# A change to a kernel

A Trainium2 kernel in raw Bass. Each change is traced through the code before it is run; then its result is given, and at the end why.

## The inputs

From the reference program:

~~~python
D_MODEL = 1024
BATCH = 1
SEQ = 256
DEPTH = 2
D_MIX = D_MODEL
D_GROUP = D_MIX // 4
HEAD_DIM = 64
RET_HEADS = D_GROUP // HEAD_DIM
ML_HEADS = D_GROUP // HEAD_DIM
CHUNK = 128
S5_CH = 16
S5_GROUPS = D_GROUP // S5_CH
S5_STATE = 64
HY_ORDER = 2
HY_EMB = 33
HY_BANDS = (HY_EMB - 1) // 2
HY_FFN = 64
HY_FAST_DECAY = 0.3
HY_SLOW_DECAY = 1.5
HY_TARGET = 1e-2
SHORT_CONV = 3
D_FF = 2816
N_EXPERTS = 8
TOP_K = 2
D_FF_EXPERT = 3584
ROPE_BASE = 10000.0
EPS = 1e-5
DN_ALPHA = (2 * DEPTH) ** 0.25
DN_BETA = (8 * DEPTH) ** -0.25
N_DENSE = (DEPTH + 1) // 2
N_MOE = DEPTH // 2
RET_COLS = 4 * D_GROUP
S5_COLS = D_GROUP
HY_COLS = (HY_ORDER + 1) * D_GROUP
ML_COLS = 4 * D_GROUP + 4 * ML_HEADS
D_IN = RET_COLS + S5_COLS + HY_COLS + ML_COLS
kernel_name = "hybrid_parallel_heads_encoder"
~~~

The reference program's inputs, by name, type and shape:

~~~text
x: float32 [1, 256, 1024]
ln_in_w: float32 [1024]
ln_in_b: float32 [1024]
w_in: float32 [2, 1024, 3088]
w_out: float32 [2, 1024, 1024]
ret_gn_w: float32 [2, 256]
s5_a_re: float32 [2, 2, 16, 64]
s5_a_im: float32 [2, 2, 16, 64]
s5_log_dt: float32 [2, 2, 16]
s5_b_re: float32 [2, 16, 64, 16]
s5_b_im: float32 [2, 16, 64, 16]
s5_c_re: float32 [2, 2, 16, 16, 64]
s5_c_im: float32 [2, 2, 16, 16, 64]
s5_d: float32 [2, 256]
s5_w_glu: float32 [2, 256, 256]
hy_conv_w: float32 [2, 3, 768]
hy_conv_b: float32 [2, 768]
hy_w1: float32 [2, 33, 64]
hy_b1: float32 [2, 64]
hy_w2: float32 [2, 64, 64]
hy_b2: float32 [2, 64]
hy_w3: float32 [2, 64, 1024]
hy_freq: float32 [2, 64]
hy_bias: float32 [2, 2, 256]
ml_conv_w: float32 [2, 3, 512]
ml_conv_b: float32 [2, 512]
ml_gate_b: float32 [2, 4, 4]
ml_gn_w: float32 [2, 256]
ln1_w: float32 [2, 1024]
ln1_b: float32 [2, 1024]
ln2_w: float32 [2, 1024]
ln2_b: float32 [2, 1024]
ffn_w1: float32 [1, 1024, 2816]
ffn_w3: float32 [1, 1024, 2816]
ffn_w2: float32 [1, 2816, 1024]
moe_router: float32 [1, 1024, 8]
moe_w1: float32 [1, 8, 1024, 3584]
moe_w3: float32 [1, 8, 1024, 3584]
moe_w2: float32 [1, 8, 3584, 1024]
~~~

## The kernel

This version passes the check below. Parts that the changes do not touch are left out, as marked.

~~~python
import math
from contextlib import ExitStack
import numpy as np
import concourse.bass as bass
from concourse import mybir
F32 = mybir.dt.float32
F32R = mybir.dt.float32r
I32 = mybir.dt.int32
ALU = mybir.AluOpType
ACT = mybir.ActivationFunctionType
AX = mybir.AxisListType
P = 128
D = 1024
L = 256
TT = L // P
KT = D // P
# ... lines 17 to 23 left out
D_FFE = 3584
NE = 8
EPS = 1e-5
ALPHA = (2 * DEPTH) ** 0.25
FC = 256
NC_FF = D_FF // FC
NC_E = D_FFE // FC
SLOTS = 4
SLOT = 3 * KT * FC
WIN_COLS = SLOT // KT
RING_MIX = 6
# ... lines 35 to 40 stand in the diff
INV2PI = 1.0 / (2.0 * math.pi)
NEG = -1.0e30
def columns(sizes):
    at, out = 0, {}
    for name, n in sizes:
        out[name] = (at, at + n)
        at += n
    return out, at
CONST, CONST_W = columns([
    ("decay", H * 3 * P), ("dft_c", 512), ("dft_s", 512), ("idft_c", 512), ("idft_s", 512),
    ("window", 512), ("rot_c", 128), ("rot_s", 128), ("mask_fw", P), ("mask_bw", P), ("before", P),
    ("iota", P), ("ident", P), ("ones", P), ("pos", 2 * L), ("pick", H * P),
    ("m0", 2), ("nm0", 2), ("halfpi", 1), ("lower", NE * NE)])
PAR, PAR_W = columns([
# ... lines 55 to 57 left out
    ("gate_w", KT * 16), ("gate_b", 16), ("router", KT * NE)])
def trunk(nc, x, ln, const, par, w_in, w_out, ffn, moe, tab, out):
    ctx = ExitStack()
    with ctx:
# ... lines 62 to 66 left out
        def sem(name):
            return ctx.enter_context(nc.semaphore(name))
# ... lines 69 to 72 left out
        ring = [sb(f"ring{i}", [P, SLOT]) for i in range(SLOTS)]
        h = sb("h", [P, TT, D])
        lnb = sb("lnb", [P, 2 * D])
        cst = sb("cst", [P, CONST_W])
        pr = sb("pr", [P, PAR_W])
        hT = sb("hT", [P, KT, L])
# ... lines 79 to 81 left out
        cv = sb("cv", [P, 10, L])
        yT = sb("yT", [P, KT, L])
        spec = sb("spec", [P, 2, TT, 512])
        sc = sb("sc", [P, 2048])
        small = sb("small", [P, 360])
        over = sb("over", [P, 8], I32)
        def over_sb(name, under, first, shape):
            return nc.alloc_sbuf_tensor_at(name, shape, F32R, offset=place_of[under] + 4 * first)
        ff_w2 = [over_sb(f"ff_w2_{n}", "lnb", i * D, [P, D]) for i, n in enumerate(("hi", "lo"))]
# ... lines 91 to 96 stand in the diff
            return cst[0:rows, a:b]
        def W(name, rows=P):
            a, b = PAR[name]
            return pr[0:rows, a:b]
        ident = K("ident")
        decay = K("decay").rearrange("p (h j) -> p h j", h=H)
        dft = [K(n).rearrange("p (t f) -> p t f", t=TT) for n in ("dft_c", "dft_s")]
# ... lines 104 to 106 left out
        z_feat = cst[64:97, CONST["pick"][0]:CONST["pick"][0] + L]
        w1_feat = pr[64:97, PAR["hy_w12"][0]:PAR["hy_w12"][1]]
# ... lines 109 to 117 left out
        st = sc[:, 512:1536].rearrange("p (b m n) -> p b m n", b=2, m=2)
        ztm = sc[:, 0:512].rearrange("p (t c) -> p t c", t=TT)
# ... lines 120 to 128 left out
        onerow = sc[0:H, 1792:2048]
        wmask = hTf[:, 0:1024].rearrange("p (q d b n) -> p q d b n", q=2, d=2, b=2)
        wml = sc[:, 256:1792].rearrange("p (q b n) -> p q b n", q=2, b=6)
        def borrowed(l):
            return [ring[(l * G_MIX1 + RING_MIX + i) % SLOTS] for i in range(2)]
# ... lines 134 to 141 left out
        s5y = sc[:, 0:512].rearrange("p (t c) -> p t c", t=TT)
        s5z = sc[:, 512:1024].rearrange("p (t n) -> p t n", t=2)
        s5s = sc[:, 1024:1536].rearrange("p (t n) -> p t n", t=2)
        cvf = cv[:, :, :].rearrange("p t n -> p (t n)")
        yTf = yT[:, :, :].rearrange("p k n -> p (k n)")
        tst = yTf.rearrange("p (b s m) -> p b s m", b=2, s=2)
        spec_half = [spec[:, s].rearrange("p t n -> p (t n)") for s in range(2)]
        work = [sc[:, :], cvf]
# ... lines 150 to 153 left out
        rnorm_ = [lnf[:, 1536:2048], cvf[:, 2048:2560]]
        fx_ = [[a[0:64, i * 256:(i + 1) * 256] for i in range(4)] for a in work]
        tfr_ = [sc[:, 1024:1536], uT[:, :, :].rearrange("p t n -> p (t n)")]
        ct_s = [[a[:, i * 512:(i + 1) * 512].rearrange("p (j c) -> p j c", c=32) for i in range(4)]
                for a in (sc, yTf)]
# ... lines 159 to 174 left out
        comb = vo[:, 160:192].rearrange("p (t e) -> p t e", t=2)
        cmp1 = vo[:, 192:320].rearrange("p (t a b) -> p t a b", t=2, a=8)
        cmp2 = vo[:, 320:448].rearrange("p (t a b) -> p t a b", t=2, a=8)
        rt1 = vo[:, 448:456]
        sil = [sc[:, i * 256:(i + 1) * 256] for i in range(2)]
        mid = sc[:, 512:768]
        onehot = sc[:, 1024:1280].rearrange("p (t s) -> p t s", t=2)
# ... lines 182 to 188 stand in the diff
        freed = sem("ring_freed")
        dch, ach, pch = sem("dve_chain"), sem("act_chain"), sem("pool_chain")
        ln_var, ln_rstd, h_ready, ht_ps, ht_ready = (
            sem("ln_var"), sem("ln_rstd"), sem("h_ready"), sem("ht_transposed"), sem("ht_ready"))
        mix_ready = sem("residual_psum")
        init = sem("init_done")
        f_mm, f_red, f_sin, f_raw, f_win, f_sq, f_sum, f_sqrt, f_pm, f_spm, f_spec = (
            sem("filt_mm"), sem("filt_reduced"), sem("filt_sin"), sem("filt_raw"), sem("filt_windowed"),
            sem("filt_squared"), sem("filt_norm_sum"), sem("filt_norm_sqrt"), sem("filt_plus_minus"),
            sem("filt_spec_mm"), sem("filt_spec"))
        c_dt, c_th, c_exp, c_cos = sem("s5_dt"), sem("s5_theta"), sem("s5_abs"), sem("s5_abar")
        t_ph, t_tab = sem("tab_phase"), sem("tab_sin")
        t_st = [sem(f"tab_stored{i}") for i in range(2)]
        s_tab = sem("s5_table_in")
        pj, u_ev, cv_c, cv_ev, rot_ev, vg_ev, vo_ev, gate_ev, silqk = (
            sem("proj_psum"), sem("u_evac"), sem("conv_centre"), sem("conv_done"), sem("rotary_done"),
            sem("ret_vg_ready"), sem("ml_vo_ready"), sem("gates_ready"), sem("ml_qk_ready"))
        z_tr, z_tm, z_sp, z_pr, z_iv, z_out = (
            sem("hy_z_transposed"), sem("hy_z_tm"), sem("hy_spec_psum"), sem("hy_product"),
            sem("hy_inverse"), sem("hy_z_ready"))
        r_tr, r_qk, r_s, r_st, r_o = (
            sem("ret_qk_transposed"), sem("ret_qkT"), sem("ret_scores"), sem("ret_decayed"), sem("ret_out"))
        n_var, n_rstd, n_y, n_tr, n_ev = (
            sem("hn_var"), sem("hn_rstd"), sem("hn_out"), sem("hn_transposed"), sem("hn_evac"))
        m_gt, m_g4, m_abs, m_exp, m_ln, m_rows, m_ct, m_cols, m_em, m_sc, m_msk, m_w, m_sw, m_nd = (
            sem("ml_gates_T"), sem("ml_gate_rows"), sem("ml_abs"), sem("ml_exp"), sem("ml_log"),
            sem("ml_rows"), sem("ml_cols_T"), sem("ml_cols"), sem("ml_floor"), sem("ml_scores"),
            sem("ml_masked"), sem("ml_weights"), sem("ml_weighted"), sem("ml_num_den"))
        b_mm, b_p, b_z, b_x, b_y, b_ysb, b_tr, b_v, b_g, b_glu, b_sig, b_out = (
            sem("s5_bu"), sem("s5_products"), sem("s5_scanned"), sem("s5_rotated"),
            sem("s5_y_psum"), sem("s5_y_tm"), sem("s5_y_transposed"), sem("s5_pre_gelu"),
            sem("s5_gelu"), sem("s5_glu_psum"), sem("s5_sigmoid"), sem("s5_out"))
        d_up, d_sil, d_pr, d_mh, d_mid, d_wh, d_dn = (
            sem("ffn_up"), sem("ffn_silu"), sem("ffn_mid_f32"), sem("ffn_mid_hi"), sem("ffn_mid"),
            sem("ffn_w2_hi"), sem("ffn_down"))
# ... lines 224 to 230 stand in the diff
            sem("ex_accumulated"))
        s_out = sem("out_written")
        def slot_use(g):
            return g % SLOTS, 16 * (g // SLOTS + 1)
        def unit_evacuated(eng, l, i):
            if i == 0:
                eng.wait_ge(u_ev, l + 1)
# ... lines 238 to 251 left out
        def _(sp):
            def load_slot(g, src, n=SLOT):
                s, _ = slot_use(g)
                if g >= SLOTS:
                    sp.wait_ge(freed, g - SLOTS + 1)
                sp.dma_start(ring[s][:, 0:n], src).then_inc(loaded[s], 16)
# ... lines 258 to 261 left out
            sp.dma_start(cst[:, :], const).then_inc(s_cst, 16)
            sp.dma_start(pr[:, :], par[0]).then_inc(s_par, 16)
            sp.dma_start(h[:, :, :], x.rearrange("(t p) d -> p t d", p=P)).then_inc(s_x, 16)
            load_ln(0)
            for l in range(DEPTH):
                g0 = l * G_MIX1
                for i in range(4):
                    load_slot(g0 + i, w_in[l, i])
# ... lines 270 to 272 left out
                for i in range(2):
                    load_slot(g0 + 4 + i, w_out[l, i], KT * 512)
# ... lines 275 to 283 left out
                for i in range(2):
                    load_slot(g0 + RING_MIX + i, ffn[i] if l == 0 else moe[i])
                sp.wait_ge(n_tr, 2 * l + 2)
                load_ln(1 + 2 * l)
                if l == 0:
# ... lines 289 to 291 left out
                    sp.dma_start(pr[:, :], par[1]).then_inc(s_par, 16)
                    for i in range(2, 4):
                        load_slot(G_FF + i, ffn[i])
                    for i in range(4, NC_FF):
                        load_slot(G_FF + i, ffn[i])
            for c in range(2, 4):
                load_slot(G_MOE + c, moe[c])
            load_ln(4)
            for c in range(4, 2 * NC_E):
                load_slot(G_MOE + c, moe[c])
            def load_experts(first, g0):
                with sp.Fori(first, NE // 2) as i:
                    for c in range(2 * NC_E):
                        s, _ = slot_use(g0 + c)
                        sp.wait_ge(freed, i * (2 * NC_E) + (g0 + c - SLOTS + 1))
# ... lines 307 to 316 stand in the diff
        @block.gpsimd
        def _(po):
            nc.gpsimd.memset(mhalf, -0.5).then_inc(init, 1)
            po.wait_ge(init, 1)
            for n in range(NLN):
                if n in (1, 3):
# ... lines 323 to 329 left out
        def _(pe):
            mm, tr = nc.tensor.matmul, nc.tensor.transpose
            def transposes_of_h(n):
                for j in range(4):
                    pe.wait_ge(h_ready, 2 * n + j // 2 + 1)
                    for q in range(4):
                        k = 4 * (j % 2) + q
                        ins = tr(bank[j][:, q * P:(q + 1) * P], h[:, j // 2, k * P:(k + 1) * P], ident)
                    ins.then_inc(ht_ps, 1)
            def pre(l, k):
                fx, fsq, pm = fx_[l], fsq_[l], pm_[l]
                if k == 0:
                    pe.wait_ge(s_par, 16 * (l + 1))
                    mm(bank[6][0:64, 0:L], w1_feat, z_feat, start=True, stop=True).then_inc(f_mm, 1)
                elif k == 1:
                    pe.wait_ge(f_sin, 2 * l + 1)
                    mm(bank[7][0:64, 0:L], W("hy_w12", 64), fx[3], start=True, stop=True).then_inc(f_mm, 1)
                elif k < 6:
# ... lines 348 to 353 left out
                    mm(bank[6 + j % 2][:, :], fx[3][:, (j // 2) * P:(j // 2 + 1) * P],
                       W("hy_w3", 64)[:, (j % 2) * 512:(j % 2 + 1) * 512], start=True, stop=True).then_inc(f_raw, 1)
                elif k == 6:
                    pe.wait_ge(f_win, 4 * l + 4)
                    for t in range(TT):
                        pe.wait_ge(f_sq, 2 * l + t + 1)
                        for d in range(2):
                            ins = mm(bank[6][:, :], K("ones"), fsq[t][:, :, d, :], start=(t == 0 and d == 0),
                                     stop=(t == 1 and d == 1))
                    ins.then_inc(f_sum, 1)
                elif k < 11:
# ... lines 365 to 370 left out
                    for t in range(TT):
                        ins = mm(bank[6 + (j + 1) % 2][:, :], dft[s][:, t, ft * P:(ft + 1) * P],
                                 pm[:, s, t].rearrange("p o c -> p (o c)"), start=(t == 0), stop=(t == 1))
                    ins.then_inc(f_spm, 1)
            def project(l):
                g0 = l * G_MIX1
                pe.wait_ge(ht_ready, 8 * l + 4)
                for i in range(13):
# ... lines 379 to 381 left out
                    if i in (0, 3, 6, 8, 10):
                        s, v = slot_use(g0 + {0: 0, 3: 1, 6: 2, 8: 3, 10: 3}[i])
                        pe.wait_ge(loaded[s], v)
                    if i < 6:
                        w = ring[(g0 + i // 3) % SLOTS][:, :].rearrange("p (k n) -> p k n", k=KT)
                        for q in range(2):
                            c = (2 * (i % 3) + q) * P
                            for k in range(KT):
                                ins = mm(b[:, q * L:(q + 1) * L], w[:, k, c:c + P], hT[:, k, :],
                                         start=(k == 0), stop=(k == KT - 1))
                    elif i < 12:
                        part, t = (i - 6) // 2, i % 2
                        w2 = [ring[(g0 + 2 + j) % SLOTS][:, :].rearrange("p (k n) -> p k n", k=KT) for j in range(2)]
                        pieces = [[(0, w2[0], 0, 512)], [(0, w2[0], 512, 256), (256, w2[1], 0, 256)],
                                  [(0, w2[1], 256, 512)]][part]
                        for o, w, c, n in pieces:
                            for k in range(KT):
                                ins = mm(b[:, o:o + n], hT[:, k, t * P:(t + 1) * P], w[:, k, c:c + n],
                                         start=(k == 0), stop=(k == KT - 1))
                    else:
                        gw = W("gate_w").rearrange("p (k n) -> p k n", k=KT)
                        for t in range(TT):
                            for k in range(KT):
                                ins = mm(b[:, t * 16:(t + 1) * 16], hT[:, k, t * P:(t + 1) * P], gw[:, k, :],
                                         start=(k == 0), stop=(k == KT - 1))
# ... lines 407 to 413 left out
            def hyena_forward(l, n):
                u = 2 * l + n
                pe.wait_ge(cv_ev, 5 * l + 3) if n == 0 else pe.wait_ge(z_out, 2 * l + 1)
                for t in range(TT):
                    for c in range(2):
                        src = cv[:, c, t * P:(t + 1) * P]
                        ins = tr(bank[0][:, t * DG + c * P:t * DG + (c + 1) * P], src, ident)
                ins.then_inc(z_tr, 1)
                pe.wait_ge(z_tm, u + 1)
                for s in range(2):
                    for ft in range(2):
                        for t in range(TT):
                            ins = mm(bank[1 + s][:, ft * DG:(ft + 1) * DG], dft[s][:, t, ft * P:(ft + 1) * P],
# ... lines 427 to 500 left out
            def ml_out(l, a):
# ... lines 502 to 507 left out
                for d in range(2):
                    for t in range(TT):
# ... lines 510 to 516 left out
                        for j, (blk, m) in enumerate(parts):
                            s0, s1 = j == 0, j == len(parts) - 1
                            c = (d * 2 + t) * H + a
                            ins = mm(bank[6][:, c:c + 1], blk, ones, start=s0, stop=s1)
                if a == H - 1:
                    ins.then_inc(m_nd, 1)
            def s5_in(l, i):
# ... lines 524 to 526 left out
                for s in range(2):
                    ins = mm(bank[3][:, s * L:(s + 1) * L], s5b[r:r + 32, i // 4, s, :],
                             uT[r:r + 32, i // 4, :], start=True, stop=True)
                ins.then_inc(b_mm, 1)
            def s5_y(l, i):
                x1, x2 = s5_work(l)[1]
                pe.wait_ge(b_x, 2 * (8 * l + i + 1))
                for t in range(TT):
                    n = 0
                    for d in range(2):
                        for xs, part in ((x1[:, 0], 0), (x2[:, 1], 0), (x1[:, 1], 1), (x2[:, 0], 1)):
                            ins = mm(bank[7][:, t * DG + i * 32:t * DG + (i + 1) * 32],
# ... lines 539 to 547 left out
            def s5_transposes(l):
                pe.wait_ge(b_ysb, l + 1)
                for c in range(2):
                    for t in range(TT):
                        ins = tr(bank[5][:, c * L + t * P:c * L + (t + 1) * P], s5y[:, t, c * P:(c + 1) * P], ident)
                ins.then_inc(b_tr, 1)
            def s5_glu(l):
                pe.wait_ge(b_g, l + 1)
                wg = W("glu").rearrange("p (k n) -> p k n", k=2)
                for c in range(2):
                    for k in range(2):
                        ins = mm(bank[4][:, c * L:(c + 1) * L], wg[:, k, c * P:(c + 1) * P], s5z[:, k, :],
                                 start=(k == 0), stop=(k == 1))
                ins.then_inc(b_glu, 1)
            def out_projection(l, ks, first=False, last=False):
                g0 = l * G_MIX1 + 4
                for hf in range(2):
                    s, v = slot_use(g0 + hf)
                    if first:
                        pe.wait_ge(loaded[s], v)
                    w = ring[s][:, 0:KT * 512].rearrange("p (k n) -> p k n", k=KT)
                    for t in range(TT):
                        for k in ks:
                            ins = mm(bank[2 * t + hf][:, :], yT[:, k, t * P:(t + 1) * P], w[:, k, :],
# ... lines 572 to 624 left out
                s5_glu(l)
                pe.wait_ge(b_out, l + 1)
                out_projection(l, (2, 3), last=True)
            def dense():
                NU = 2 * NC_FF
                def up(u):
                    g = G_FF + u // 2
# ... lines 632 to 641 stand in the diff
                    pe.wait_ge(d_mid, 2 * u + 2)
                    for t in range(TT):
                        for hf in range(2):
                            for n, (i, j) in enumerate(SPLIT):
                                ins = mm(bank[2 * t + hf][:, :], ff_mid[i][:, u % 2, t * P:(t + 1) * P],
                                         ff_w2[j][:, hf * 512:(hf + 1) * 512], start=(u == 0 and n == 0),
                                         stop=(u == NU - 1 and n == 2))
                    ins.then_inc(d_dn, 1)
                pe.wait_ge(ht_ready, 8)
                for u in range(NU):
                    up(u)
                    if u:
                        down(u - 1)
                    if u < NPRE:
                        pre(1, u)
                down(NU - 1)
# ... lines 658 to 667 left out
            rw = W("router").rearrange("p (k n) -> p k n", k=KT)
            for t in range(TT):
                for k in range(KT):
                    ins = mm(bank[6][:, t * NE:(t + 1) * NE], hT[:, k, t * P:(t + 1) * P], rw[:, k, :],
                             start=(k == 0), stop=(k == KT - 1))
            ins.then_inc(q_lg, 1)
            pe.wait_ge(q_sel, 1)
            sel = rt[1]
            mm(bank[7][:, 0:NE], K("before"), sel[:, 0, :], start=True, stop=True)
            mm(bank[7][:, NE:2 * NE], K("ones"), sel[:, 0, :], start=True, stop=False)
# ... lines 678 to 694 stand in the diff
            def scatter(v, par, q0):
                if q0 == 0:
                    pe.wait_ge(e_y, v * 2 + 2)
                    pe.wait_ge(e_t, v + 1)
                for q in (q0, q0 + 1):
                    if q >= 2:
                        pe.wait_ge(e_acc, v * 4 + (q - 1))
                    mm(bank[6 + q % 2][:, :], place[par][:, (q // 2) * P:(q // 2 + 1) * P],
                       yex[:, (q % 2) * 512:(q % 2 + 1) * 512], start=True, stop=True).then_inc(e_sc, 1)
            def expert(v, n, j, loads):
# ... lines 705 to 718 stand in the diff
                    for hf in range(2):
                        for f in range(2):
                            for m, (a, b) in enumerate(SPLIT):
                                ins = mm(bank[2 * j + hf][:, :], ex_mid[a][:, c % 2, f * P:(f + 1) * P],
                                         ex_w2[b][:, f, hf * 512:(hf + 1) * 512],
# ... lines 724 to 730 stand in the diff
                        down(c - 1)
                    if c in (3, 5):
# ... lines 733 to 746 stand in the diff
                        def loads(c, j=j):
                            return i * (16 * 2 * NC_E // SLOTS) + slot_use(G_MOE + (n0 + j) * NC_E + c)[1]
                        expert(i * 2 + (v0 + j), i * 2 + (n0 + j), j, loads)
                scatter(v0 + NE, 1, 0)
                scatter(v0 + NE, 1, 2)
            all_experts(0)
            crowded = pe.value_load(over[0:1, 0:1], min_val=0, max_val=1)
# ... lines 754 to 756 left out
        def _(ac):
            act = nc.scalar.activation
            def evacuate_h(n):
                for j in range(4):
                    ac.wait_ge(ht_ps, 4 * n + j + 1)
                    k = 4 * (j % 2)
                    act(hT[:, k:k + 4, (j // 2) * P:(j // 2 + 1) * P],
                        bank[j][:, :].rearrange("p (q n) -> p q n", q=4), ACT.Copy).then_inc(ht_ready, 1)
# ... lines 765 to 798 left out
            def project(l):
                for i in range(13):
                    b = bank[i % 4]
                    if i == 0:
                        ac.wait_ge(pj, 13 * l + 1)
                        act(uT[:, :, :], b[:, :].rearrange("p (t n) -> p t n", t=2), ACT.Copy).then_inc(u_ev, 1)
                    elif i < 6:
                        ac.wait_ge(pj, 13 * l + i + 1)
                        for q in range(2):
                            t = 2 * (i - 1) + q
                            act(cv[:, t, :], b[:, q * L:(q + 1) * L], ACT.Identity,
                                scale=conv_w[:, t, 1:2], bias=conv_w[:, t, 3:4]).then_inc(cv_c, 1)
                    elif i < 8:
                        ac.wait_ge(cv_ev, 5 * l + i - 2)
                        j = 6 + 2 * (i - 6)
                        act(cv[:, j:j + 2, :], cv[:, j:j + 2, :], ACT.Silu).then_inc(silqk, 1)
                    elif i < 10:
                        ac.wait_ge(pj, 13 * l + i + 1)
                        t = i - 8
                        act(vg[:, t, 0:256], b[:, 0:256], ACT.Copy)
                        act(vg[:, t, 256:512], b[:, 256:512], ACT.Silu).then_inc(vg_ev, 1)
                    elif i < 12:
                        ac.wait_ge(pj, 13 * l + i + 1)
                        t = i - 10
                        act(vo[:, t * 512:t * 512 + 256], b[:, 0:256], ACT.Copy)
# ... lines 824 to 827 left out
            def hyena(l, n):
                u = 2 * l + n
                ac.wait_ge(z_tr, u + 1)
                act(sc[:, 0:512], bank[0][:, :], ACT.Copy).then_inc(z_tm, 1)
            def head_out(m, b, gn, k0):
# ... lines 833 to 835 left out
                for c in range(2):
                    ins = act(yT[:, k0 + c, :], bank[b][:, c * L:(c + 1) * L], ACT.Copy, scale=gn[:, c:c + 1])
                ins.then_inc(n_ev, 1)
            def ret_qk(l):
                for half in range(2):
                    ac.wait_ge(r_tr, 2 * l + half + 1)
                    act(qkT[:, 2 * half:2 * half + 2, :], bank[4 + half][:, :].rearrange("p (q n) -> p q n", q=2),
                        ACT.Copy).then_inc(r_qk, 1)
            def mlstm(l):
                ac.wait_ge(m_gt, l + 1)
                for j in range(2):
                    act(g4[:, 2 * j:2 * j + 2, :], bank[5 + j][0:H, :].rearrange("p (k n) -> p k n", k=2),
                        ACT.Copy).then_inc(m_g4, 1)
# ... lines 849 to 870 left out
            def s5(l):
                ac.wait_ge(b_y, 8 * (l + 1))
                act(sc[:, 0:512], bank[7][:, :], ACT.Copy).then_inc(b_ysb, 1)
# ... lines 874 to 879 left out
            for l in range(DEPTH):
# ... lines 881 to 888 left out
                if l == 0:
                    for u in range(2 * NC_FF):
# ... lines 891 to 893 left out
                        act(ff_mid[0][:, u % 2, :], mid, ACT.Copy).then_inc(d_mh, 1)
                        if u:
                            ac.wait_ge(d_dn, u)
                        w2 = ring[slot_use(G_FF + u // 2)[0]][:, 2 * KT * FC + (u % 2) * D:][:, 0:D]
                        act(ff_w2[0][:, :], w2, ACT.Copy).then_inc(d_wh, 1)
                        if u < NPRE:
                            pre(1, u)
# ... lines 901 to 921 stand in the diff
                        act(ex_w2[0][:, f, :], w2[:, f, :], ACT.Copy).then_inc(e_wh, 1)
# ... lines 923 to 936 stand in the diff
                all_experts(1)
        @block.vector
        def _(ve):
            tt, ts, stt = nc.vector.tensor_tensor, nc.vector.tensor_scalar, nc.vector.scalar_tensor_tensor
            count = [0]
            def link(ins):
# ... lines 943 to 945 left out
            def layer_norm(n):
# ... lines 947 to 955 left out
                for t in range(TT):
                    ins = stt(out=h[:, t, :], in0=h[:, t, :], scalar=mv[:, t, 0:1], in1=lnb[:, 0:D],
                              op0=ALU.subtract, op1=ALU.mult)
# ... lines 959 to 969 left out
            def pre(l, k):
                fx, filt, pm, rnorm, tfr = fx_[l], filt_[l], pm_[l], rnorm_[l], tfr_[l]
                if k in (0, 1):
# ... lines 973 to 976 left out
                    link(ts(fx[1], fx[1], MAGIC, None, ALU.subtract))
# ... lines 978 to 987 left out
                elif k == 6:
                    ve.wait_ge(f_win, 4 * l + 4)
                    for t in range(TT):
                        for s, m in enumerate(("m0", "nm0")):
# ... lines 992 to 1000 left out
                elif k == 11:
# ... lines 1002 to 1007 left out
                    link(ts(tf, th, MAGIC, MAGIC, ALU.add, ALU.subtract))
                    tt(tf, th, tf, ALU.subtract).then_inc(c_th, 1)
# ... lines 1010 to 1012 left out
                    link(ts(n1, n1, 1.0, None, ALU.subtract))
# ... lines 1014 to 1020 left out
                    tt(n2, dt_, th, ALU.subtract)
# ... lines 1022 to 1025 left out
                elif k == 12:
# ... lines 1027 to 1034 left out
                    tt(cr, ct_[0], ct_[1], ALU.subtract)
                    link(stt(out=ci, in0=ct_[2], scalar=-1.0, in1=ct_[3], op0=ALU.mult, op1=ALU.subtract))
                elif k < 21:
# ... lines 1038 to 1050 left out
                    link(ts(kk, ph, MAGIC, MAGIC, ALU.add, ALU.subtract))
                    if i:
                        ve.wait_ge(t_tab, 3 * v)
                    tt(tfr, ph, kk, ALU.subtract).then_inc(t_ph, 1)
# ... lines 1055 to 1104 left out
            def hyena_gate(l, n):
# ... lines 1106 to 1114 left out
                tt(dst, cv[:, 0:2, :], cv[:, 2 + 2 * n:4 + 2 * n, :], ALU.mult).then_inc(z_out, 1)
# ... lines 1116 to 1143 left out
            def ml_rows_b(l):
# ... lines 1145 to 1153 left out
                stt(out=nmrow, in0=acum, scalar=-1.0, in1=crow, op0=ALU.mult, op1=ALU.subtract).then_inc(m_rows, 1)
# ... lines 1155 to 1221 left out
            def s5_end(l):
# ... lines 1223 to 1228 left out
                tt(yT[:, 2:4, :], s5z, s5s, ALU.mult).then_inc(b_out, 1)
# ... lines 1230 to 1259 left out
            for l in range(DEPTH):
# ... lines 1261 to 1266 left out
                if l == 0:
                    for u in range(2 * NC_FF):
                        ve.wait_ge(d_sil, u + 1)
                        tt(mid, sil[u % 2], bank[4 + u % 2][:, L:2 * L], ALU.mult).then_inc(d_pr, 1)
                        ve.wait_ge(d_mh, u + 1)
                        tt(ff_mid[1][:, u % 2, :], mid, ff_mid[0][:, u % 2, :].bitcast(F32), ALU.subtract
                           ).then_inc(d_mid, 1)
                        ve.wait_ge(d_wh, u + 1)
                        w2 = ring[slot_use(G_FF + u // 2)[0]][:, 2 * KT * FC + (u % 2) * D:][:, 0:D]
                        tt(ff_w2[1][:, :], w2, ff_w2[0][:, :].bitcast(F32), ALU.subtract).then_inc(d_mid, 1)
# ... lines 1277 to 1289 left out
            tt(el, lg, bc(rt1[:, 0:2], 2, NE), ALU.subtract).then_inc(q_l, 1)
            for t in range(TT):
                a, b = bc(lg[:, t, :], 1, NE), bc(lg[:, t, :], 2, NE)
# ... lines 1293 to 1295 left out
            for t in range(TT):
                ins = tt(cmp2[:, t], cmp2[:, t], K("lower").rearrange("p (a b) -> p a b", a=NE), ALU.mult)
# ... lines 1298 to 1310 left out
            tt(comb[:, :, 0:NE], el, bc(rt1[:, 4:6], 2, NE), ALU.mult)
# ... lines 1312 to 1315 left out
            tt(posx[:, :, 0:NE], rt[4], bank[7][:, 0:16].rearrange("p (t e) -> p t e", t=2), ALU.add).then_inc(q_px, 1)
            ve.wait_ge(q_px, 1)
            link(nc.vector.memset(acc, 0.0))
            def prepare(e):
                for t in range(TT):
                    ts(onehot[:, t, :], K("iota"), posx[:, t, bass.ds(e, 1)], None, ALU.is_equal)
                    ins = ts(gated[:, t, :], K("iota"), posx[:, t, bass.ds(e, 1)], comb[:, t, bass.ds(e, 1)],
                             ALU.is_equal, ALU.mult)
                ins.then_inc(e_p, 1)
            def placed(v, j):
                ve.wait_ge(e_tm, v + 1)
                nc.vector.tensor_copy(place[j], bank[6][:, 0:L]).then_inc(e_t, 1)
            def add(v, q0):
                for q in (q0, q0 + 1):
# ... lines 1330 to 1360 stand in the diff
                        expert(i * 2 + j, i * 2 + (v0 + j), i * 2 + (n0 + j), j)
# ... lines 1362 to 1367 stand in the diff
                ts(posx, posx, float(P), None, ALU.subtract).then_inc(q_px, 1)
                ve.wait_ge(q_px, 3)
                all_experts(1)
            link(stt(out=h[:, :, :], in0=h[:, :, :], scalar=ALPHA, in1=acc, op0=ALU.mult, op1=ALU.add))
            layer_norm(4)
def constants():
    c = np.zeros((P, CONST_W), np.float64)
    def put(name, a, rows=P):
        s, e = CONST[name]
        c[0:rows, s:e] = np.asarray(a).reshape(rows, e - s)
# ... lines 1378 to 1390 left out
    put("rot_c", np.concatenate([np.cos(ang), np.cos(ang)], -1))
    put("rot_s", np.concatenate([-np.sin(ang), np.sin(ang)], -1))
    put("mask_fw", np.where(p[:, None] <= p[None, :], 0.0, NEG))
# ... lines 1394 to 1396 left out
    put("ident", np.eye(P))
# ... lines 1398 to 1401 left out
    put("pos", np.tile(np.stack([f, L - 1 - f]).reshape(1, -1), (P, 1)))
    put("pick", np.kron(np.eye(H), np.ones((1, P))), H)
    s, _ = CONST["pick"]
    c[64:97, s:s + L] = np.concatenate([t[None], np.cos(bands[:, None] * w), -np.sin(bands[:, None] * w)], 0)
# ... lines 1406 to 1408 left out
    e = np.arange(NE)
    put("lower", np.tile((e[None, :] < e[:, None]).reshape(1, -1), (P, 1)))
    return c.astype(np.float32)
def parameters(a):
    out = np.zeros((DEPTH, P, PAR_W), np.float32)
    for l in range(DEPTH):
        o = out[l]
        def put(name, v, rows=P):
            s, e = PAR[name]
            o[0:rows, s:e] = np.asarray(v).reshape(rows, e - s)
        cw = np.concatenate([a["hy_conv_w"][l], a["ml_conv_w"][l]], 1)
        cb = np.concatenate([a["hy_conv_b"][l], a["ml_conv_b"][l]])[None]
        put("conv", np.concatenate([cw, cb]).reshape(4, 10, P).transpose(2, 1, 0))
        put("hy_bias", a["hy_bias"][l].reshape(2, 2, P).transpose(2, 0, 1))
        for n, k in (("ret_gn", "ret_gn_w"), ("ml_gn", "ml_gn_w"), ("s5_d", "s5_d")):
            put(n, a[k][l].reshape(2, P).T)
        for n in ("a_re", "a_im"):
            put(n, a["s5_" + n][l].reshape(2, 8, P).transpose(2, 1, 0))
        dt = np.repeat(a["s5_log_dt"][l].reshape(2, 8, 2, 1), N_STATE, 3)
        put("log_dt", dt.reshape(2, 8, P).transpose(2, 1, 0))
        cc = np.zeros((2, N_STATE, 2, 8, 2, 2, S5_CH), np.float32)
        bb = np.zeros((4, 2, S5_CH, 2, 2, 2, N_STATE), np.float32)
        for r, n in enumerate(("re", "im")):
            cs = a["s5_c_" + n][l].reshape(2, 8, 2, S5_CH, N_STATE)
            bs = a["s5_b_" + n][l].reshape(2, 4, 2, N_STATE, S5_CH)
# ... lines 1434 to 1438 left out
        put("glu", a["s5_w_glu"][l].reshape(2, P, DG).transpose(1, 0, 2))
        put("hy_w12", a["hy_w2"][l], 64)
        s, e = PAR["hy_w12"]
# ... lines 1442 to 1444 left out
        put("hy_b2", a["hy_b2"][l], 64)
        put("hy_freq", a["hy_freq"][l], 64)
        put("gate_w", a["w_in"][l][:, 3072:3088].reshape(KT, P, 16).transpose(1, 0, 2))
        gb = a["ml_gate_b"][l].reshape(1, 16)
        put("gate_b", np.broadcast_to(gb, (P, 16)))
        put("router", a["moe_router"][0].reshape(KT, P, NE).transpose(1, 0, 2))
# ... lines 1451 to 1459 stand in the diff
    a = {k: np.asarray(v) for k, v in inputs.items()}
    w_in = np.stack([
        np.concatenate([a["w_in"][l][:, c0:c1] for c0, c1 in ((1024, 2560), (0, 1024), (2560, 3072))], 1)
        .reshape(KT, P, 4, WIN_COLS).transpose(2, 1, 0, 3).reshape(4, P, SLOT) for l in range(DEPTH)])
    w_out = np.stack([a["w_out"][l].reshape(KT, P, 2, 512).transpose(2, 1, 0, 3).reshape(2, P, KT * 512)
                      for l in range(DEPTH)])
    moe = np.empty((NE * NC_E, P, SLOT), np.float32)
    for e in range(NE):
        moe[e * NC_E:(e + 1) * NC_E] = chunks(a["moe_w1"][0, e], a["moe_w3"][0, e], a["moe_w2"][0, e])
    norms = [("ln_in_w", "ln_in_b", None)] + [(f"ln{k}_w", f"ln{k}_b", l) for l in range(DEPTH) for k in (1, 2)]
    rows = [np.concatenate([a[w] if l is None else a[w][l], a[b] if l is None else a[b][l]]) for w, b, l in norms]
    ln = np.broadcast_to(np.stack(rows)[:, None, :], (len(rows), P, 2 * D)).copy()
    arrays = {
        "x": a["x"].reshape(L, D), "ln": ln, "const": constants(), "par": parameters(a), "w_in": w_in,
        "w_out": w_out, "ffn": chunks(a["ffn_w1"][0], a["ffn_w3"][0], a["ffn_w2"][0]), "moe": moe}
# ... lines 1475 to 1480 left out
    return r.results[0]["out"].reshape(1, L, D)
~~~

## The check

Each version is built for the chip and then run in the instruction-level simulator with its race detector on. The run must end, and the outputs must be finite and agree with the reference within bounds. A version can fail by a data race, a semaphore race, a deadlock, NaN or inf, wrong values, a read of memory that it has not written, or a refusal by the build. The simulator fills memory that was never written with NaN and refuses most reads of bytes that still belong to an earlier tile.

## Change 1, to the kernel above

~~~diff
--- before.py
+++ after.py
@@ -35,6 +35,8 @@
 G_FF = RING_MIX
 G_MIX1 = G_FF + NC_FF
 G_MOE = G_MIX1 + RING_MIX
+NS = 6
+HS = NS // 2
 SPLIT = ((0, 0), (1, 0), (0, 1))
 MAGIC = 12582912.0
 TURN = 6.2831850
@@ -91,6 +93,11 @@
         ff_mid = [over_sb(f"ff_mid_{n}", "sc", 1024 + i * 512, [P, 2, L]) for i, n in enumerate(("hi", "lo"))]
         ex_w2 = [over_sb(f"ex_w2_{n}", a, 0, [P, 2, D]) for n, a in (("hi", "hT"), ("lo", "spec"))]
         ex_mid = [over_sb("ex_mid_hi", "cv", 2048, [P, 2, L]), over_sb("ex_mid_lo", "uT", 0, [P, 2, L])]
+        UP = NS * 2 * FC
+        assert UP + NS * P <= CONST["mask_fw"][0] and UP <= PAR["gate_w"][0]
+        ex_up = [over_sb("ex_up_hi", "cst", 0, [P, NS, 2 * FC]), over_sb("ex_up_lo", "pr", 0, [P, NS, 2 * FC])]
+        ex_x = [[over_sb("ex_x0_hi", "cv", 0, [P, NS, P]), over_sb("ex_x0_lo", "cv", NS * P, [P, NS, P])],
+                [over_sb("ex_x1_hi", "cst", UP, [P, NS, P]), over_sb("ex_x1_lo", "yT", 1024, [P, NS, P])]]
         bank = [ctx.enter_context(nc.psum_tensor(f"bank{i}", [P, 512], F32)) for i in range(8)]
         def K(name, rows=P):
             a, b = CONST[name]
@@ -182,7 +189,7 @@
         gated = sc[:, 1280:1536].rearrange("p (t s) -> p t s", t=2)
         place = [sc[:, 1536 + i * 256:1792 + i * 256] for i in range(2)]
         acc = ret[:, :].rearrange("p (t d) -> p t d", t=2)
-        xg = [cvf[:, i * 1024:(i + 1) * 1024].rearrange("p (k s) -> p k s", k=KT) for i in range(2)]
+        xf = [a.rearrange("p (k s) -> p k s", s=P) for a in (cvf[:, 2 * NS * P:(NS + KT) * P], sc[:, 768:1024])]
         yex = yTf[:, 0:1024]
         s_cst, s_x, s_par, s_ln = sem("const_in"), sem("x_in"), sem("params_in"), sem("ln_in")
         loaded = [sem(f"slot{i}_loaded") for i in range(SLOTS)]
@@ -224,7 +231,9 @@
         q_lg, q_l, q_ex, q_sel, q_pos, q_px = (
             sem("router_logits"), sem("router_centred"), sem("router_exp"), sem("router_selected"),
             sem("router_pos_psum"), sem("router_done"))
-        e_pr, e_mh, e_wh = sem("ex_mid_f32"), sem("ex_mid_hi"), sem("ex_w2_hi")
+        e_pr, e_mt, e_mh, e_wh, e_uh, e_ul, e_uu, e_xh = (
+            sem("ex_mid_f32"), sem("ex_mid_transposed"), sem("ex_mid_hi"), sem("ex_w2_hi"), sem("ex_up_hi_ready"),
+            sem("ex_up_split"), sem("ex_up_used"), sem("ex_x_hi"))
         e_p, e_g, e_xg, e_tm, e_t, e_up, e_sil, e_mid, e_dn, e_y, e_sc, e_acc = (
             sem("ex_onehot"), sem("ex_gather_psum"), sem("ex_x"), sem("ex_place_psum"), sem("ex_place"),
             sem("ex_up"), sem("ex_silu"), sem("ex_mid"), sem("ex_down"), sem("ex_y"), sem("ex_scatter_psum"),
@@ -307,10 +316,14 @@
                         sp.dma_start(ring[s][:, :], moe[bass.ds(i * (2 * NC_E) + c, 1)].rearrange("a p n -> (a p) n")
                                      ).then_inc(loaded[s], 16)
             load_experts(1, G_MOE)
+            load_slot(G_MOE + NE * NC_E, moe[0])
             sp.wait_ge(q_px, 1)
             crowded = sp.value_load(over[0:1, 0:1], min_val=0, max_val=1)
             with sp.If(crowded == 1):
-                load_experts(0, G_MOE + NE * NC_E)
+                for c in range(1, 2 * NC_E):
+                    load_slot(G_MOE + NE * NC_E + c, moe[c])
+                load_experts(1, G_MOE + NE * NC_E)
+                load_slot(G_MOE + 2 * NE * NC_E, moe[0])
             sp.wait_ge(h_ready, 2 * NLN)
             sp.dma_start(out.rearrange("(t p) d -> p t d", p=P), h[:, :, :]).then_inc(s_out, 16)
             sp.wait_ge(s_out, 16)
@@ -632,10 +645,10 @@
                     s, v = slot_use(g)
                     if u % 2 == 0:
                         pe.wait_ge(loaded[s], v)
+                    wt = ring[s][:, 0:2 * KT * FC].rearrange("p (k w n) -> p k w n", k=KT, w=2)
                     for w in range(2):
-                        wt = ring[s][:, w * KT * FC:(w + 1) * KT * FC].rearrange("p (k n) -> p k n", k=KT)
                         for k in range(KT):
-                            ins = mm(bank[4 + u % 2][:, w * L:(w + 1) * L], wt[:, k, (u % 2) * P:(u % 2 + 1) * P],
+                            ins = mm(bank[4 + u % 2][:, w * L:(w + 1) * L], wt[:, k, w, (u % 2) * P:(u % 2 + 1) * P],
                                      hT[:, k, :], start=(k == 0), stop=(k == KT - 1))
                     ins.then_inc(d_up, 1)
                 def down(u):
@@ -678,17 +691,16 @@
             mm(bank[7][:, NE:2 * NE], K("before"), sel[:, 1, :], start=False, stop=True)
             mm(bank[7][:, 2 * NE:3 * NE], K("ones"), sel[:, 0, :], start=True, stop=False)
             mm(bank[7][:, 2 * NE:3 * NE], K("ones"), sel[:, 1, :], start=False, stop=True).then_inc(q_pos, 1)
-            def gather(v):
+            def gather(v, j):
                 pe.wait_ge(e_p, v + 1)
-                for j in range(2):
-                    for q in range(4):
-                        k = 4 * j + q
-                        for t in range(TT):
-                            ins = mm(bank[6 + j][:, q * P:(q + 1) * P], h[:, t, k * P:(k + 1) * P],
-                                     onehot[:, t, :], start=(t == 0), stop=(t == 1))
-                    ins.then_inc(e_g, 1)
+                for q in range(4):
+                    k = 4 * j + q
+                    for t in range(TT):
+                        ins = mm(bank[6 + j][:, q * P:(q + 1) * P], h[:, t, k * P:(k + 1) * P],
+                                 onehot[:, t, :], start=(t == 0), stop=(t == 1))
+                ins.then_inc(e_g, 1)
             def placing(v):
-                pe.wait_ge(e_xg, v * 2 + 2)
+                pe.wait_ge(e_xg, v * 2 + 1)
                 for t in range(TT):
                     ins = tr(bank[6][:, t * P:(t + 1) * P], gated[:, t, :], ident)
                 ins.then_inc(e_tm, 1)
@@ -705,14 +717,27 @@
                 def up(c):
                     s = slot_use(G_MOE + j * NC_E + c)[0]
                     pe.wait_ge(loaded[s], loads(c))
-                    for w in range(2):
-                        wt = ring[s][:, w * KT * FC:(w + 1) * KT * FC].rearrange("p (k n) -> p k n", k=KT)
-                        for f in range(2):
-                            o = (2 * w + f) * P
-                            for k in range(KT):
-                                ins = mm(bank[4 + c % 2][:, o:o + P], wt[:, k, f * P:(f + 1) * P], xg[j][:, k, :],
-                                         start=(k == 0), stop=(k == KT - 1))
+                    b = bank[4 + c % 2]
+                    for q in range(2):
+                        pe.wait_ge(e_ul, (n * NC_E + c) * 2 + (q + 1))
+                        if c == 0:
+                            pe.wait_ge(e_xg, v * 2 + (q + 1))
+                        for k in range(HS * q, HS * (q + 1)):
+                            for m, (x_, w_) in enumerate(SPLIT):
+                                ins = mm(b[:, :], ex_x[j][x_][:, k, :], ex_up[w_][:, k, :],
+                                         start=(k == 0 and m == 0), stop=False)
+                        ins.then_inc(e_uu, 1)
+                        if q == 0 and c:
+                            mid_transposes(c - 1)
+                    wt = ring[s][:, 0:2 * KT * FC].rearrange("p (k n) -> p k n", k=KT)
+                    for k in range(NS, KT):
+                        ins = mm(b[:, :], xf[j][:, k - NS, :], wt[:, k, :], start=False, stop=(k == KT - 1))
                     ins.then_inc(e_up, 1)
+                def mid_transposes(c):
+                    pe.wait_ge(e_pr, n * NC_E + (c + 1))
+                    for f in range(2):
+                        ins = tr(bank[4 + c % 2][:, f * P:(f + 1) * P], mid[:, f * P:(f + 1) * P], ident)
+                    ins.then_inc(e_mt, 1)
                 def down(c):
                     pe.wait_ge(e_mid, n * NC_E + (c + 1))
                     pe.wait_ge(freed, n * NC_E + (G_MOE + c + 1))
@@ -724,7 +749,6 @@
                                          start=(c == 0 and f == 0 and m == 0),
                                          stop=(c == NC_E - 1 and f == 1 and m == 2))
                     ins.then_inc(e_dn, 1)
-                pe.wait_ge(e_xg, v * 2 + 2)
                 for c in range(NC_E):
                     up(c)
                     if c:
@@ -733,14 +757,17 @@
                         scatter(v, 1 - j, c - 3)
                     if c == 8:
                         pe.wait_ge(e_acc, v * 4 + 4)
-                        gather(v + 1)
+                        gather(v + 1, 0)
                     if c == 10:
                         placing(v + 1)
+                mid_transposes(NC_E - 1)
+                gather(v + 1, 1)
                 down(NC_E - 1)
             pe.sem_inc(e_dn, 1)
             def all_experts(b):
                 v0, n0 = b * (NE + 1), b * NE
-                gather(v0)
+                gather(v0, 0)
+                gather(v0, 1)
                 placing(v0)
                 with pe.Fori(0, NE // 2) as i:
                     for j in range(2):
@@ -901,21 +928,34 @@
                     evacuate_h(2)
             ac.wait_ge(q_l, 1)
             act(rt[2], rt[2], ACT.Exp).then_inc(q_ex, 1)
-            def take_x(v, j):
-                for q in range(2):
-                    ac.wait_ge(e_g, v * 2 + (q + 1))
-                    act(xg[j][:, 4 * q:4 * q + 4, :], bank[6 + q][:, :].rearrange("p (k s) -> p k s", k=4),
-                        ACT.Copy).then_inc(e_xg, 1)
+            def take_x(v, j, q):
+                ac.wait_ge(e_g, v * 2 + (q + 1))
+                b = bank[6 + q][:, :].rearrange("p (k s) -> p k s", k=4)
+                if q:
+                    act(xf[j], b[:, NS - 4:4, :], ACT.Copy)
+                act(ex_x[j][0][:, 4 * q:min(4 * q + 4, NS), :], b[:, 0:min(4, NS - 4 * q), :], ACT.Copy
+                    ).then_inc(e_xh, 1)
+            def split_up(g, q, loaded_value, s):
+                if q == 0:
+                    ac.wait_ge(loaded[s], loaded_value)
+                wt = ring[s][:, 0:2 * KT * FC].rearrange("p (k n) -> p k n", k=KT)
+                act(ex_up[0][:, HS * q:HS * (q + 1), :], wt[:, HS * q:HS * (q + 1), :], ACT.Copy).then_inc(e_uh, 1)
             def take_y(n, j):
                 ac.wait_ge(e_dn, n * NC_E + 1)
                 for q in range(2):
                     act(yex[:, q * 512:(q + 1) * 512], bank[2 * j + q][:, :], ACT.Copy).then_inc(e_y, 1)
-            def expert(v, n, j):
+            def expert(v, n, j, loads):
+                def mid_hi(c):
+                    ac.wait_ge(e_mt, n * NC_E + (c + 1))
+                    act(ex_mid[0][:, c % 2, :], bank[4 + c % 2][:, 0:L], ACT.Copy).then_inc(e_mh, 1)
                 for c in range(NC_E):
+                    if c:
+                        mid_hi(c - 1)
+                    for q in range(2):
+                        ac.wait_ge(e_uu, (n * NC_E + c) * 2 + (q + 1))
+                        split_up(n * NC_E + (c + 1), q, loads(c + 1), slot_use(G_MOE + j * NC_E + c + 1)[0])
                     ac.wait_ge(e_up, n * NC_E + (c + 1))
                     act(sil[c % 2], bank[4 + c % 2][:, 0:L], ACT.Silu).then_inc(e_sil, 1)
-                    ac.wait_ge(e_pr, n * NC_E + (c + 1))
-                    act(ex_mid[0][:, c % 2, :], mid, ACT.Copy).then_inc(e_mh, 1)
                     ac.wait_ge(e_dn, n * NC_E + (c + 1))
                     w2 = ring[slot_use(G_MOE + j * NC_E + c)[0]][:, 2 * KT * FC:].rearrange("p (f n) -> p f n", f=2)
                     for f in range(2):
@@ -923,14 +963,21 @@
                     if c == 1:
                         take_y(n, 1 - j)
                     if c == 8:
-                        take_x(v + 1, 1 - j)
+                        take_x(v + 1, 1 - j, 0)
+                mid_hi(NC_E - 1)
+                take_x(v + 1, 1 - j, 1)
             def all_experts(b):
                 v0, n0 = b * (NE + 1), b * NE
-                take_x(v0, 0)
+                take_x(v0, 0, 0)
+                take_x(v0, 0, 1)
                 with ac.Fori(0, NE // 2) as i:
                     for j in range(2):
-                        expert(i * 2 + (v0 + j), i * 2 + (n0 + j), j)
+                        def loads(c, j=j):
+                            return i * (16 * 2 * NC_E // SLOTS) + slot_use(G_MOE + (n0 + j) * NC_E + c)[1]
+                        expert(i * 2 + (v0 + j), i * 2 + (n0 + j), j, loads)
                 take_y(n0 + NE, 1)
+            for q in range(2):
+                split_up(0, q, slot_use(G_MOE)[1], slot_use(G_MOE)[0])
             all_experts(0)
             crowded = ac.value_load(over[0:1, 0:1], min_val=0, max_val=1)
             with ac.If(crowded == 1):
@@ -1330,31 +1377,51 @@
                     ve.wait_ge(e_sc, v * 4 + (q + 1))
                     part = acc[:, q // 2, (q % 2) * 512:(q % 2 + 1) * 512]
                     tt(part, part, bank[6 + q % 2][:, :], ALU.add).then_inc(e_acc, 1)
+            def x_lo(v, j, q):
+                ve.wait_ge(e_xh, v * 2 + (q + 1))
+                a, b = 4 * q, min(4 * q + 4, NS)
+                tt(ex_x[j][1][:, a:b, :], bank[6 + q][:, 0:(b - a) * P].rearrange("p (k s) -> p k s", s=P),
+                   ex_x[j][0][:, a:b, :].bitcast(F32), ALU.subtract).then_inc(e_xg, 1)
+            def up_lo(g, q, s):
+                ve.wait_ge(e_uh, g * 2 + (q + 1))
+                wt = ring[s][:, 0:2 * KT * FC].rearrange("p (k n) -> p k n", k=KT)
+                k = slice(HS * q, HS * (q + 1))
+                tt(ex_up[1][:, k, :], wt[:, k, :], ex_up[0][:, k, :].bitcast(F32), ALU.subtract).then_inc(e_ul, 1)
             def expert(e, v, n, j):
+                def mid_lo(c):
+                    ve.wait_ge(e_mh, n * NC_E + (c + 1))
+                    tt(ex_mid[1][:, c % 2, :], bank[4 + c % 2][:, 0:L], ex_mid[0][:, c % 2, :].bitcast(F32),
+                       ALU.subtract).then_inc(e_mid, 1)
                 for c in range(NC_E):
+                    if c:
+                        mid_lo(c - 1)
+                    for q in range(2):
+                        up_lo(n * NC_E + (c + 1), q, slot_use(G_MOE + j * NC_E + c + 1)[0])
                     ve.wait_ge(e_sil, n * NC_E + (c + 1))
                     tt(mid, sil[c % 2], bank[4 + c % 2][:, L:2 * L], ALU.mult).then_inc(e_pr, 1)
-                    ve.wait_ge(e_mh, n * NC_E + (c + 1))
-                    tt(ex_mid[1][:, c % 2, :], mid, ex_mid[0][:, c % 2, :].bitcast(F32), ALU.subtract
-                       ).then_inc(e_mid, 1)
                     w2 = ring[slot_use(G_MOE + j * NC_E + c)[0]][:, 2 * KT * FC:].rearrange("p (f n) -> p f n", f=2)
                     for f in range(2):
                         ve.wait_ge(e_wh, (n * NC_E + c) * 2 + (f + 1))
                         ins = tt(ex_w2[1][:, f, :], w2[:, f, :], ex_w2[0][:, f, :].bitcast(F32), ALU.subtract)
                     ins.then_inc(freed, 1)
-                    ve.wait_ge(e_mid, n * NC_E + (c + 1))
                     if c in (3, 5):
                         add(v, c - 3)
                     if c == 6:
                         ve.wait_ge(e_tm, v + 1)
                         prepare(e + 1)
+                    if c == 8:
+                        x_lo(v + 1, 1 - j, 0)
                     if c == 10:
                         placed(v + 1, 1 - j)
+                mid_lo(NC_E - 1)
+                x_lo(v + 1, 1 - j, 1)
             def all_experts(b):
                 v0, n0 = b * (NE + 1), b * NE
                 nc.vector.memset(place[1], 0.0).then_inc(q_px, 1)
                 ve.wait_ge(q_px, 2 * b + 2)
                 prepare(0)
+                x_lo(v0, 0, 0)
+                x_lo(v0, 0, 1)
                 placed(v0, 0)
                 with ve.Fori(0, NE // 2) as i:
                     for j in range(2):
@@ -1362,6 +1429,8 @@
                 add(v0 + NE, 0)
                 add(v0 + NE, 2)
                 ve.wait_ge(e_acc, 4 * (v0 + NE) + 4)
+            for q in range(2):
+                up_lo(0, q, slot_use(G_MOE)[0])
             all_experts(0)
             crowded = ve.value_load(over[0:1, 0:1], min_val=0, max_val=1)
             with ve.If(crowded == 1):
@@ -1451,9 +1520,9 @@
     return out
 def chunks(w1, w3, w2):
     n = w1.shape[1] // FC
-    up = [w.reshape(KT, P, n, FC).transpose(2, 1, 0, 3).reshape(n, P, KT * FC) for w in (w1, w3)]
+    up = np.stack([w.reshape(KT, P, n, FC).transpose(2, 1, 0, 3) for w in (w1, w3)], 3).reshape(n, P, 2 * KT * FC)
     down = w2.reshape(n, 2, P, D).transpose(0, 2, 1, 3).reshape(n, P, 2 * D)
-    return np.concatenate(up + [down], 2)
+    return np.concatenate([up, down], 2)
 def kernel(**inputs):
     import concourse.bacc as _bacc
     from concourse.bass_utils import run_bass_kernel_spmd as _run
~~~

### Trace

1. Diff, in order.
- Constants: `NS = 6`, `HS = 3`.
- Overlays: `ex_up` hi on `cst` and lo on `pr`, each 6×512; `ex_x[0]` in `cv`, `ex_x[1]` in `cst` from 3072 and `yT` from 1024.
- `xg` becomes `xf` (k = 6, 7) in `cvf` and `sc[:, 768:1024]`.
- New semaphores: `e_mt`, `e_uh`, `e_ul`, `e_uu`, `e_xh`.
- SP: one extra slot loaded after pass 0, and the crowded pass reindexed.
- Dense `up`: w1 and w3 interleaved per k; `chunks` follows.
- PE: `gather` split per half, `placing` waits for half 0 only, `up` puts slots on partitions, `mid_transposes` added, and expert's opening `e_xg` wait moved into `up(0)`.
- ACT: `take_x` per half, `split_up`, `mid_hi`.
- DVE: `x_lo`, `up_lo`, `mid_lo`; the in-loop `e_mid` wait removed.

2. Do the overlays collide with live data? `cst` uses 0–3072 and 3072–3840. `decay` ends at 1536, the four DFT tables at 3584, `window` at 4096 and the rotations at 4352, where `mask_fw` starts. `ident`, `ones`, `before` and `iota` lie above that. In `cv`: 0–768, 768–1536, `xf[0]` 1536–1792, `ex_mid[0]` 2048–2560. In `yT`: `yex` 0–1024, `ex_x[1]` lo 1024–1792. The `pr` limit is asserted against `gate_w`, and the router comes after it. `xf[1]` sits between `mid` (512–768) and `onehot` (1024). All disjoint.

3. Layout of weights. Both `up` hunks and `chunks` put row k as [w1 256 | w3 256]. Dense reads `wt[:, k, w, ...]`; the experts read 512 columns per k. The output bank is then [slots, w1 | w3], so Silu on `0:L` and the product on `L:2*L` match. `mid` is [slots, 256], and two transposes give [f, slots], as `down` expects in `ex_mid[...][:, c % 2, f * P:(f + 1) * P]`. Values agree.

4. Accumulation group in `up`. `start` holds only at k = 0, m = 0, and `stop` at k = 7. Between the halves, `mid_transposes(c - 1)` writes bank 4+(c-1)%2, the other bank, so its bits are not cleared. DVE's `mid_lo` and `x_lo` each take one PSUM input, which the Trainium skill's PSUM page allows.

5. Could `up(c+1)` overwrite the bank still read by `mid_lo(c-1)`? PE runs `up(c)`, `down(c-1)`, `up(c+1)`; `down(c-1)` has `pe.wait_ge(e_mid, n * NC_E + (c + 1))` with its own c, raised by that `mid_lo`. Ordered.

6. `ex_up` is single-buffered. First trip: `split_up(0, q)` raises `e_uh` to 1, 2; `up_lo` raises `e_ul` to 1, 2; `up(0)` waits 1 and 2 and raises `e_uu` to 1, 2. ACT waits those values before writing chunk 1 over the same half. DVE's lo write follows `e_uh`. A middle trip, n=0, c=7, has waits 15 and 16 on both sides. Counts match.

7. Deadlock? `mid_hi(c-1)` needs `e_mt` from `up(c)` after its first half, which needs `e_ul` from DVE's trip c-1 and `e_pr` of c-1. At c = 8 PE gathers half 0 with `e_p` from DVE's trip 6; ACT and DVE follow. No cycle shows.

8. Last trip: ACT asks for chunk 112. `G_MOE` = 23, so g = 135, slot 3, `loaded` value 544. `load_slot(G_MOE + NE * NC_E, moe[0])` provides it, waiting `freed` at 132 of the 135 reached by then. The loop expression at i = 3 adds 112 per pair to the j = 1 base and also reaches 544. Supplied.

9. `prepare(e + 1)` waits `e_tm`, yet half 1 of `gather` now comes after `placing`. Is `onehot` overwritten early? DVE ran `x_lo(v, j, 1)` at the end of the previous expert; it waits `e_xh`, which follows `e_g`. PE had finished that gather.

10. Bank 6 in the next expert: `gather(v+1, 0)` is read by ACT (`e_xh`) and by DVE in `x_lo`, which raises `e_xg` to 2(v+1)+1; `placing` waits exactly that. `placed` then raises `e_t`, which `scatter` waits on. Closed.

11. Bank 7: `gather(v+1, 1)` writes it, ACT copies it, and DVE's `x_lo(v + 1, 1 - j, 1)` reads it. The next writer is `scatter` at q = 1. Inside the loop that comes at c = 3, after `up(0)` waited `e_xg` at `v * 2 + 2`. Ordered inside the loop.

12. The same bank after the loop, pass 0: v = 7 is the last expert, so half 1 belongs to v+1 = 8, and there is no `up(0)` for 8. PE runs `gather(8, 1)`, `down(13)`, then `scatter(v0 + NE, 1, 0)`. What does that scatter wait for?
- `e_y` at 18, from ACT's `take_y(n0 + NE, 1)`. ACT's own read of bank 7 precedes it on the queue, but ACT waits for nothing from DVE after `e_xh`; its only wait there is `e_dn`.
- `e_t` at 9, from `placed(8, ...)` in DVE's trip c = 10, earlier than `x_lo(8, 0, 1)`.
- `e_acc` only for q ≥ 2, so q = 1 has none.

13. Does `down(13)` supply the edge? Its `e_mid` comes from `mid_lo(NC_E - 1)`, which DVE issues just before `x_lo(v + 1, 1 - j, 1)`; its `freed` is older still. The `e_xg` value 18 is waited by no PE instruction between that read and the scatter. So DVE's read of bank 7 and PE's `mm(bank[6 + q % 2][:, :], ...)` at q = 1 are ordered by nothing.

14. Was that so before? Then only ACT read the gathered data in these banks, and `e_y` from the same ACT queue ordered that read. The added DVE reader is outside that chain. The Trainium skill's PSUM page says a TensorE write beside a VectorE read in one bank and quadrant is a collision, so the pair is a real hazard even though the extra expert's data is not used.

15. How likely is the overlap in time? PE still has `down(13)`, and ACT two 512-column copies, before the scatter, so DVE's 256-column subtraction normally ends first. Values would then be right; only a detector working from ordering objects.

16. Remaining places. `xf` is written before the `e_xh` copy on ACT's queue, and PE reads it after `e_xg`. The `mid` rewrite is held by `mid_lo(c-1)`, which follows `e_mt`. The crowded pass starts with chunk 112 already split, and SP continues from c = 1. Nothing else opens.

17. Weighing: the layout, counts and slot numbers hold. The one fault is the unordered bank-7 read by `x_lo(8, 0, 1)` against the final scatter, present on every run of the tail. The forecast is a data race reported there; a pass remains possible if only actual overlap counts.

Verdict before the run: it fails with a data race (chance of passing: 21 in 100).

### Result

The version failed with a data race.

~~~text
PsumBankConflict: PSUM bank conflict (core 0): PE WRITE(bank7) and the earlier DVE READ(bank7) both use PSUM bank 7, partitions 0-31, and nothing orders them: the earlier instruction is DVE instruction #1490 and engine PE is only synchronized with DVE instructions through #1489.
Prior Instruction I-9838 : DVE TensorTensor wait:S[ex_x_hi]>=R[DVE_tmp_9835] out=[dt.float32r@ex_x0_lo_60_set+512:[[768, 128], [1, 256]]] in=[dt.float32@bank7_set:[[512, 128], [1, 256]], dt.float32@ex_x0_hi_59_set+512:[[768, 128], [1, 256]]] op=AluOpType.subtract  update:S[ex_x]++1
Current Instruction I-4462 :  PE Matmult out=[dt.float32@bank7_set:[[512, 128], [1, 512]]] in=[dt.float32@yT_set+512:[[2048, 128], [1, 512]], dt.float32@sc_set+1792:[[2048, 128], [1, 128]]] start_tensor_calc=True stop_tensor_calc=True tile_size=(128, 128) tile_position=(0, 0)  update:S[ex_scatter_psum]++1
~~~

## Trying a fix

Steps 12 and 13 found this: DVE #1490 (I-9838) is `x_lo(8, 0, 1)`, and I-4462 is the tail scatter at q = 1. PE must wait for `e_xg` at 18 first; at the top of the tail one wait serves both passes, and `up(0)` already covers the loop.

~~~diff
--- before.py
+++ after.py
@@ -775,4 +775,5 @@
                             return i * (16 * 2 * NC_E // SLOTS) + slot_use(G_MOE + (n0 + j) * NC_E + c)[1]
                         expert(i * 2 + (v0 + j), i * 2 + (n0 + j), j, loads)
+                pe.wait_ge(e_xg, (v0 + NE) * 2 + 2)
                 scatter(v0 + NE, 1, 0)
                 scatter(v0 + NE, 1, 2)
~~~

The wait asks for 18 in pass 0 and 36 in a crowded pass, exactly what the last `x_lo` reaches, so its bank 7 read precedes the scatter. No cycle arises: `x_lo` needs `e_mh` and `e_xh`, raised by ACT before `take_y`, and PE's last gather precedes the wait. Later increments follow PE's next gather. What remains is a fault hidden after the loop or a wrong value in the final comparison; a pass is likely. Chance of passing: 88 in 100.

The patched version passed the check.

The run confirms that the added wait orders DVE's tail read before PE's scatter; the patched version was not run on a chip. The patch cures the fault and keeps the whole change. Placed before both matmuls of that scatter, it also holds q = 0, which writes bank 6 and did not need it. The printed lines show no other place to mend. Whether the crowded pass ran is not shown.

## Why change 1 failed

The rule is in the message and on the Trainium skill's PSUM page: a TensorE write and a VectorE read of one bank and quadrant must be ordered. In the passing kernel `placing` waited `e_xg` at `v * 2 + 2`, covering both halves, and `e_y` came later from the same ACT queue; the change lowered that wait to `+ 1` and had DVE read the gathered half in bank 7 as well.

On a chip an overlap raises `PSUM_COLLISION` (1004); whether they overlap there is not run.

The trace in hindsight. The forecast before the first run was right. Steps 11 to 13 decided it, and their counts 18, 9 and 18 recount correctly; the patched version passed with just the wait that step 13 found missing.

One count in step 8 is false. Its "135 reached by then" is one too many: DVE's last trip raises `freed` to 135 only after its `up_lo` of chunk 112, so at most 134 is reached when that slot is needed; the wait at 132 is still met.

Step 15's "normally ends first" is a timing guess, not run; the message reports the missing order and says nothing of an overlap in time.

To carry over. When a change gives data in a PSUM bank a second reading engine, follow the final, prefetched trip past the loop, and check that the bank's next writer on another engine is ordered after that read, by a wait on the reader's increment or on one that follows it.
